# A change to a kernel

A Trainium2 kernel in raw Bass. Each change is traced through the code before it is run; then its result is given, and at the end why.

## The inputs

From the reference program:

~~~python
D_MODEL = 1024
BATCH = 1
SEQ = 1024
DEPTH = 1
RET_HEADS = 4
RET_HEAD_DIM = D_MODEL // 2 // RET_HEADS
RET_WIDTH = RET_HEADS * RET_HEAD_DIM
RET_CHUNK = 128
DN_HEADS = 4
DN_HEAD_DIM = D_MODEL // 2 // DN_HEADS
DN_WIDTH = DN_HEADS * DN_HEAD_DIM
DN_CHUNK = 64
CONV_WIDTH = 4
ROPE_THETA = 10000.0
N_GROUPS = 4
EXPERTS_PER_GROUP = 8
N_EXPERTS = N_GROUPS * EXPERTS_PER_GROUP
TOP_K = 2
D_EXPERT = D_MODEL // 2
N_MOD = 6
NORM_EPS = 1e-6
IN_COLS = 4 * RET_WIDTH + 4 * DN_WIDTH + 2 * DN_HEADS
GRID_W = 64
NA_HEAD_DIM = 64
NA_WIDTH = D_MODEL // 2
NA_HEADS = NA_WIDTH // NA_HEAD_DIM
NA_KH = 8
NA_KW = 16
GLA_HEADS = 4
GLA_VAL_WIDTH = D_MODEL - NA_WIDTH
GLA_DV = GLA_VAL_WIDTH // GLA_HEADS
GLA_DK = GLA_DV // 2
GLA_KEY_WIDTH = GLA_HEADS * GLA_DK
GLA_GATE_RANK = 16
GLA_GATE_NORM = 16.0
GLA_CHUNK = 64
D_MIX = NA_WIDTH + GLA_VAL_WIDTH
D_FF = 4 * D_MODEL
D_IN = sum(IN_SPLITS)
EPS = 1e-6
_drawn_inputs = setup_inputs
def setup_inputs(seed=0):
    out = dict(first_inputs(seed))
    for name, value in second_inputs(seed + 1).items():
        if name != "x":
            out[name + "_2"] = value
    return out
def setup_inputs(seed=0):
    import zlib
    import numpy as np
    out = dict(_drawn_inputs(seed))
    spreads = {}
    factors = {'dn_norm_w': 3.976,
     'norm2_w': 2.831,
     'b_group': 3.707,
     'b_expert': 5.624,
     'final_norm_w': 4.217,
     'ln_mix_g_2': 3.141,
     'na_rpb_2': 143.125,
     'gla_gate_bias_fwd_2': 4.309,
     'gla_gate_bias_bwd_2': 4.503,
     'gla_norm_g_2': 20.675,
     'ln_ff_g_2': 10.845,
     'ln_final_g_2': 21.625}
    for name, (base, spread) in spreads.items():
        noise = np.random.default_rng([zlib.crc32(name.encode()), seed]).standard_normal(out[name].shape)
        drawn = base * np.exp(spread * noise) if base else spread * noise
        out[name] = __import__('jax').numpy.asarray(drawn.astype(out[name].dtype))
    for name, factor in factors.items():
        out[name] = (out[name] * factor).astype(out[name].dtype)
    return out
~~~

## The kernel

This version passes the check below. Parts that the changes do not touch are left out, as marked.

~~~python
import itertools
import math
from collections import namedtuple
from contextlib import ExitStack
import numpy as np
import concourse.bass as bass
from concourse import mybir
F32 = mybir.dt.float32
I32 = mybir.dt.int32
U32 = mybir.dt.uint32
ALU = mybir.AluOpType
ACT = mybir.ActivationFunctionType
AX = mybir.AxisListType
ds = bass.ds
P = 128
T = 1024
D = 1024
NT = T // P
NK = D // P
# ... lines 20 to 25 left out
DC = 64
GROUPS, PER_GROUP = 4, 8
NE = GROUPS * PER_GROUP
DE = D // 2
FULLS = 2 * T // (P // 2 + 1)
BLOCKS = FULLS + NE // 2
ROWS, W = 16, 64
KH, KW = 8, 16
# ... lines 34 to 42 left out
KEPT = 6 * P + 2 + 8 + W
EARLY_AT, TABLES_AT, A_AT, N_AT, U_AT = 3584, 11136, 11904, 11904 + 32 * KB, 11904 + 64 * KB
# ... lines 45 to 78 left out
        m.inc = (sem, step)
# ... lines 80 to 83 left out
    def up(self):
        self.made += 1
        return Mark(self.sem, self.made * self.step, self.step)
    def now(self):
        return Mark(self.sem, self.made * self.step, self.step)
    def __call__(self, n):
        return Mark(self.sem, (self.base + n) * self.step, self.step)
class Program:
    def __init__(self, nc, ctx, io):
        self.nc, self.ctx, self.io, self.signals, self.named = nc, ctx, io, {}, {}
        self.spare, self.count = {1: [], 16: []}, 0
        self.V, self.A, self.G = self.flag("vector_order"), self.flag("scalar_order"), self.flag("gpsimd_order")
        self.barrier = Signal(nc.alloc_semaphore("barrier"), "barrier")
    def flag(self, name, step=1, new=False):
        if name not in self.signals:
            was = None if new else next((x for x in self.spare[step] if x.name == name), None) or (self.spare[step][0] if self.spare[step] else None)
            if was is None:
                self.count += 1
                self.signals[name] = Signal(self.nc.alloc_semaphore(f"{name}_{self.count}"), name, step, alone=new)
# ... lines 103 to 106 left out
    def on(self, names, loads="", gathers="", way=""):
        names, loads, gathers = names.split(), loads.split(), gathers.split()
        made = [self.flag(n + way) for n in names] + [self.flag(n + way, 16) for n in loads] + [self.flag(n + way, 16, new=True) for n in gathers]
        return namedtuple("Signals", names + loads + gathers)(*made)
    def retire(self, signals):
        for signal in signals:
            self.signals.pop(signal.name)
            if not signal.alone:
                self.spare[signal.step].append(signal)
    def area(self, name, shape, dtype=F32):
        self.named[name] = self.named.get(name, 0) + 1
        return self.nc.sbuf_tensor(f"{name}_{self.named[name]}", list(shape), dtype)
# ... lines 119 to 138 left out
def wide(ap, axis, n):
    shape = list(ap.shape)
    shape.insert(axis, n)
    return ap.unsqueeze(axis).broadcast_to(shape)
# ... lines 143 to 160 left out
def spread(dram, n, parts=P):
    return bass.AP(dram.tensor, dram.offset, [[0, parts], [1, n]])
def heads(ap, d=DH):
    return ap.rearrange("p (h d) -> p h d", d=d)
def transposes(k, bank, src, n=4):
    for h in range(n):
        t = k.nc.tensor.transpose(bank[:, h * P:(h + 1) * P], src[:, h * P:(h + 1) * P], k.c("ident"))
# ... lines 168 to 175 left out
def front_at(kb):
    return N_AT + int(kb * KB)
# ... lines 178 to 196 left out
def front_ada_load(k, s, b, q):
# ... lines 198 to 200 left out
    rows = k.io["w_ada"][q % NK * P:(q % NK + 1) * P, q // NK * 2 * D:(q // NK + 1) * 2 * D]
# ... lines 202 to 205 left out
def front_sync(k, s, b):
    sy, io = k.nc.sync, k.io
# ... lines 208 to 213 left out
    for n, got in enumerate((s.x_got_0, s.x_got_1, s.x_got_2, s.x_got_3)):
        rows = io["x"][2 * n * P:2 * (n + 1) * P, :].rearrange("(m p) c -> p m c", p=P)
# ... lines 216 to 223 left out
    for at, parts in ((2, range(11, 14)), (3, range(14, 20))):
# ... lines 225 to 246 left out
    v, V = k.nc.vector, k.V
# ... lines 248 to 289 left out
def front_turned_vector(k, s, hT, affine, i):
    v = k.nc.vector
    v.wait_ge(*s.turned_1(i + 1))
    for f in range(4, NK):
        src = k.bank[5 + 2 * (i % 2)][:, (f - 4) * P:(f - 3) * P]
        v.tensor_scalar(hT[:, f, i * P:(i + 1) * P], src, affine[:, 0, f:f + 1], affine[:, 1, f:f + 1], ALU.mult, ALU.add).then_inc(*s.half_1_out.up().inc)
def front_turned_scalar(k, s, hT, affine, i):
    a = k.nc.scalar
    a.wait_ge(*s.turned_0(i + 1))
    for f in range(4):
        src = k.bank[4 + 2 * (i % 2)][:, f * P:(f + 1) * P]
# ... lines 301 to 381 left out
    for at, bank in (((2 * D, 5), (2 * D + BANK, 6), (5 * D, 7)), ((5 * D + BANK, 4),))[n]:
        pe.matmul(k.bank[bank][:, :], k.c("ones"), b.acc[:, at:at + BANK], start=True, stop=True).then_inc(*s.rest_made.up().inc)
def rotary_vector(k, s, b):
    v, V = k.nc.vector, k.V
    two_pi = 2.0 * np.pi
    parts, rest = [], two_pi
# ... lines 388 to 392 left out
    ang, cnt, red = b.ang[:, :, :], b.cnt[:, :, :], b.red[:, :, :]
# ... lines 394 to 397 left out
    for n, turn in enumerate((0.0, 0.25)):
# ... lines 399 to 404 left out
        src = ang
        for part in parts:
            v.wait_ge(*V.now())
            v.scalar_tensor_tensor(red, cnt, -float(part), src, ALU.mult, ALU.add).then_inc(*V.up().inc)
            src = red
# ... lines 410 to 434 left out
def retention_sync(k, s, zero, y_rows, rpb_rows, conv_s, conv_b):
    sy = k.nc.sync
    sy.dma_start(rpb_rows, wide(k.io["rpb"], 2, W)).then_inc(*s.rpb_spread.up().inc)
    sy.wait_ge(*s.zeroed(2))
    rows = y_rows.rearrange("(p b) (r c) -> p (b r) c", p=P, c=P)
# ... lines 440 to 471 left out
    v, V = k.nc.vector, k.V
    gamma = [1.0 - 2.0 ** (-5.0 - h) for h in range(RH)]
    bank = k.bank[3 * n:3 * n + 3]
# ... lines 475 to 540 left out
def retention_scalar(k, s, b, f, retT, n):
    a = k.nc.scalar
    bank = k.bank[3 * n:3 * n + 3]
    for i in range(n, NT, 2):
# ... lines 545 to 556 left out
        src = bank[2][:, :].rearrange("p (h t) -> p h t", h=RH)
# ... lines 558 to 561 left out
    bank = k.bank[3 * n:3 * n + 3]
# ... lines 563 to 625 left out
    sy, io = k.nc.sync, k.io
# ... lines 627 to 646 left out
def near_bias_scalar(k, s, b, rpb_rows):
    RW = 2 * W - 1
    for h in range(NAH):
        src = bass.AP(rpb_rows.tensor, rpb_rows.offset + h * (2 * KH - 1) * W * RW + W - 1, [[RW - 1, W], [W * RW, 2 * KH - 1], [1, W]])
# ... lines 651 to 661 left out
def thin_projection(k, w, xT, rows, bank):
    for f in range(NK):
        for h in range(2):
            t = k.nc.tensor.matmul(k.bank[bank + h][thin_side(h, rows), :], w[:, f, :], xT[:, f, h * BANK:(h + 1) * BANK], start=f == 0, stop=f == NK - 1)
    return t
# ... lines 667 to 741 left out
    v, V = k.nc.vector, k.V
# ... lines 743 to 786 left out
def delta_conv_gpsimd(k, s, b, dtok, z, d):
# ... lines 788 to 792 left out
    for j in range(12):
        rows = dtok[:, :, j * P:(j + 1) * P]
# ... lines 795 to 843 left out
def delta_vector(k, one, s, b, d, dtok, z, state, n):
    v, V = k.nc.vector, k.V
    bank = delta_banks(k, n)
    U, X, R, o = b.gb, b.qT, b.kT, b.B
    yield from pause(n * DELTA_LAG)
    for c in range(NT // STREAMS):
# ... lines 850 to 871 left out
        v.tensor_tensor(heads(b.dec), heads(b.B), wide(k.c("level1"), 1, RH), ALU.mult).then_inc(*m.inc)
        v.wait_ge(*m)
        mu = s.U_ready.up()
        v.scalar_tensor_tensor(heads(U), heads(b.dec), -1.0, wide(k.c("ident"), 1, RH), ALU.mult, ALU.add).then_inc(*mu.inc)
# ... lines 876 to 878 left out
        v.scalar_tensor_tensor(heads(X), heads(bank[0][:, :]), -1.0, wide(k.c("ident"), 1, RH), ALU.mult, ALU.add).then_inc(*mx.inc)
        yield
        for level in range(1, TOP + 1):
            yield from pause(3)
            if level < TOP:
# ... lines 884 to 886 left out
                v.tensor_tensor(X, X, bank[(level + 1) % 2][:, :], ALU.subtract).then_inc(*mx.inc)
# ... lines 888 to 903 left out
        v.tensor_reduce(b.ss, heads(b.at), AX.X, ALU.add).then_inc(*s.sums_ready.up().inc)
# ... lines 905 to 910 left out
def delta_scalar(k, s, b, deltaT, n):
    a = k.nc.scalar
    bank = delta_banks(k, n)
    Y, vn, o, sq = b.eg, b.qT, b.B, b.at
    yield from pause(n * DELTA_LAG)
    for c in range(NT // STREAMS):
# ... lines 917 to 945 left out
        src = bank[0][:, :].rearrange("p (h t) -> p h t", h=RH)
        a.activation(deltaT[:, :, i * P:(i + 1) * P], src, ACT.Copy).then_inc(*s.mix_out.up().inc)
        yield
def delta_gpsimd(k, s, b, d, dtok, n):
    g = k.nc.gpsimd
    BM = (b.dec, b.kb)
    yield from pause(n * DELTA_LAG)
    for c in range(NT // STREAMS):
# ... lines 954 to 957 left out
        g.tensor_tensor(heads(b.gb), wide(k.c("until"), 1, RH), wide(d.gl[:, i, :], 2, P), ALU.mult).then_inc(*s.spread.up().inc)
        g.tensor_tensor(heads(b.kb), heads(krow), wide(d.beta[:, i, :], 2, DH), ALU.mult).then_inc(*s.spread.up().inc)
        yield from pause(4)
        g.wait_ge(*s.exps(2 * (c + 1)))
        g.tensor_tensor(heads(b.dec), heads(b.dec), wide(k.c("until"), 1, RH), ALU.mult).then_inc(*s.scaled.up().inc)
        yield from pause(2)
        g.wait_ge(*s.turned(4 * c + 2))
        g.wait_ge(*s.spread(2 * (c + 1)))
        g.tensor_tensor(heads(krow), heads(krow), wide(d.etail[:, i, :], 2, DH), ALU.mult).then_inc(*s.scaled.up().inc)
# ... lines 967 to 971 left out
        g.tensor_tensor(heads(BM[1]), heads(b.B), wide(k.c("level2"), 1, RH), ALU.mult).then_inc(*s.BM_next.up().inc)
        yield from pause(2)
        for level in range(1, TOP + 1):
            yield
            if level < TOP:
                g.wait_ge(*s.BX_made(TOP * c + level))
                g.tensor_tensor(heads(BM[(level + 1) % 2]), heads(b.B), wide(k.c(f"level{LEVELS[level + 1]}"), 1, RH), ALU.mult).then_inc(*s.BM_next.up().inc)
# ... lines 979 to 983 left out
def delta_tensor(k, one, s, b, dtok, state, n):
    pe = k.nc.tensor
    bank = delta_banks(k, n)
    BM, U, X, Y, R, vn, o = (b.dec, b.kb), b.gb, b.qT, b.eg, b.kT, b.qT, b.B
    yield from pause(n * DELTA_LAG)
    for c in range(NT // STREAMS):
        i = STREAMS * c + n
        row = dtok[:, i, :]
        yield
        pe.wait_ge(*s.spread(2 * c + 1))
# ... lines 994 to 999 left out
        transposes(k, bank[1], row[:, 0:BANK]).then_inc(*s.turned.up().inc)
        yield
        pe.wait_ge(*s.dec_shifted(c + 1))
        transposes(k, bank[0], row[:, BANK:2 * BANK]).then_inc(*s.turned.up().inc)
        yield
        pe.wait_ge(*s.gated(2 * c + 1))
        pe.wait_ge(*s.spread(2 * (c + 1)))
# ... lines 1007 to 1022 left out
        for level in range(1, TOP + 1):
            pe.wait_ge(*s.BM_next(TOP * c + level))
            pe.wait_ge(*s.X_ready(TOP * c + level))
            for h in range(RH):
                t = pe.matmul(bank[level % 2][:, head(h)], BM[level % 2][:, head(h)], X[:, head(h)], start=True, stop=True)
# ... lines 1028 to 1053 left out
        for h in range(RH):
            pe.matmul(bank[1][:, head(h)], row[:, BANK + h * P:BANK + (h + 1) * P], vn[:, head(h)], start=True, stop=True)
# ... lines 1056 to 1064 left out
def residual_areas(k, gate1):
    f = front_at
    return Residual([k.at(f"w_mixed{h}", f(16 * h), P, NK, BANK) for h in range(2)], [k.at(f"x_mixed{m}", f(32 + 4 * m), P, D) for m in range(NT)],
                    [k.at(f"xn_mixed{n}", f(64 + 4 * n), P, D) for n in range(2)], [k.at(f"gated{n}", f(72 + 2 * n), P, BANK) for n in range(4)],
                    k.at("ss_mixed", f(80), P, NT), gate1)
def residual_signals(k):
    return k.on("out_made rows_gated x_added squared eps_added rstd xn_ready turned_0 turned_1 half_0_out half_1_out",
                "w_got_0 w_got_1 x_got_0 x_got_1 x_got_2 x_got_3 x_stored xn_stored_0 xn_stored_1", way="_res")
def residual_prefetch(k, s, b, delta_s):
    sy = k.nc.sync
    for h, (got, tiles) in enumerate(((s.w_got_0, (0, 1, 2)), (s.w_got_1, (2, 3, 4, 5)))):
        for i in tiles:
# ... lines 1077 to 1094 stand in the diff
        sy.wait_ge(*s.xn_ready(m + 1))
        sy.dma_start(xn_out[m * P:(m + 1) * P, :], b.xn[m % 2][:, :]).then_inc(*(s.xn_stored_0, s.xn_stored_1)[m % 2].up().inc)
# ... lines 1097 to 1102 stand in the diff
        for h in range(2):
            if m == 0:
                pe.wait_ge(*(s.w_got_0, s.w_got_1)[h](1))
            if m >= 2:
                pe.wait_ge(*s.rows_gated(2 * (m - 2) + h + 1))
            for f in range(NK):
                mixed = retT[:, f, m * P:(m + 1) * P] if f < RH else deltaT[:, f - RH, m * P:(m + 1) * P]
                t = pe.matmul(k.bank[2 * (m % 2) + h][:, :], mixed, b.w[h][:, f, :], start=f == 0, stop=f == NK - 1)
            t.then_inc(*s.out_made.up().inc)
        if m:
            residual_turn(k, s, b, m - 1)
# ... lines 1114 to 1123 left out
def residual_vector(k, s, b, hT, affine):
    v = k.nc.vector
    for m in range(NT + 1):
# ... lines 1127 to 1133 left out
        if m:
            v.wait_ge(*s.turned_1(m))
            for f in range(4, NK):
                src = k.bank[5 + 2 * ((m - 1) % 2)][:, (f - 4) * P:(f - 3) * P]
                v.tensor_scalar(hT[:, f, (m - 1) * P:m * P], src, affine[:, 2, f:f + 1], affine[:, 3, f:f + 1], ALU.mult, ALU.add).then_inc(*s.half_1_out.up().inc)
# ... lines 1139 to 1150 left out
def residual_scalar(k, s, b, hT, affine):
    a = k.nc.scalar
    for m in range(NT + 1):
        if m < NT:
            x, xn, ss = b.x[m][:, :], b.xn[m % 2][:, :], b.ss[:, m:m + 1]
            a.wait_ge(*s.x_added(2 * (m + 1)))
            if m >= 2:
                a.wait_ge(*s.turned_1(m - 1))
                a.wait_ge(*(s.xn_stored_0, s.xn_stored_1)[m % 2](m // 2))
            a.activation(xn, x, ACT.Square, scale=D ** -0.5, accum_out=ss).then_inc(*s.squared.up().inc)
            a.wait_ge(*s.squared(m + 1))
            a.wait_ge(*s.rstd(m + 1))
            a.activation(xn, x, ACT.Copy, scale=ss).then_inc(*s.xn_ready.up().inc)
        if m:
            a.wait_ge(*s.turned_0(m))
# ... lines 1166 to 1194 stand in the diff
        at += -at % 32
        made = k.at(f"{stage}_{name}", at, P, *shape, dt=dt)
# ... lines 1197 to 1207 stand in the diff
        t = pe.transpose(k.bank[6 * (m // 4)][:, m * NL:(m + 1) * NL], b.lT[side, m * P:(m + 1) * P], k.c("ident")[side, side])
    t.then_inc(*s.logits_made.up().inc)
    pe.wait_ge(*s.chosen_ready(1))
    flat = lambda ap: ap.rearrange("p m e -> p (m e)")
# ... lines 1212 to 1217 stand in the diff
            t = pe.matmul(k.bank[3][:, 0:BLOCKS], (b.hp0, b.hp1)[j][:, :], (b.hb0, b.hb1)[j][:, :], start=n + j == 0, stop=n + j == NT)
            t.then_inc(*s.places_read.up().inc)
def route_scalar(k, s, b):
    a = k.nc.scalar
    for h in range(2):
        side = thin_side(h, NL)
        a.wait_ge(*s.columns_made(1))
        a.activation(b.lT[side, h * BANK:(h + 1) * BANK], k.bank[4 + h][side, :], ACT.Copy).then_inc(*s.columns_out.up().inc)
    a.wait_ge(*s.group_shifted(1))
# ... lines 1227 to 1236 stand in the diff
        v.wait_ge(*V.now())
        if n == 0:
            v.tensor_tensor(b.sel[:, :, :], src, pick, ALU.mult).then_inc(*V.up().inc)
        else:
            v.tensor_tensor(b.both[:, :, 0:PER_GROUP], src, pick, ALU.mult).then_inc(*V.up().inc)
            v.wait_ge(*V.now())
            v.tensor_tensor(b.sel[:, :, :], b.sel[:, :, :], b.both[:, :, 0:PER_GROUP], ALU.add).then_inc(*V.up().inc)
    v.tensor_scalar(a2, ixf[:, :, 0:1].squeeze(2), float(PER_GROUP), None, ALU.mult).then_inc(*V.up().inc)
    v.wait_ge(*V.now())
    for n in range(NT):
        v.max(top[:, n, :], b.sel[:, n, :]).then_inc(*V.up().inc)
    v.wait_ge(*V.now())
    for n in range(NT):
        v.max_index(ix[:, n, :], top[:, n, :], b.sel[:, n, :]).then_inc(*V.up().inc)
    v.wait_ge(*V.now())
    v.tensor_copy(ixf[:, :, 0:2], ix[:, :, 0:2]).then_inc(*V.up().inc)
    v.wait_ge(*V.now())
    v.tensor_tensor(ixf[:, :, 0:2], ixf[:, :, 0:2], wide(a2, 2, 2), ALU.add).then_inc(*V.up().inc)
    v.wait_ge(*V.now())
    v.tensor_tensor(a2, top[:, :, 1:2].squeeze(2), top[:, :, 0:1].squeeze(2), ALU.subtract).then_inc(*s.ratio_ready.up().inc)
    v.wait_ge(*s.ratio_exp(1))
    v.scalar_tensor_tensor(a3, a2, 1.0, a1, ALU.add, ALU.mult).then_inc(*V.up().inc)
    v.wait_ge(*V.now())
    v.reciprocal(gates[:, :, 0:1].squeeze(2), a3).then_inc(*V.up().inc)
    v.wait_ge(*V.now())
    v.tensor_tensor(gates[:, :, 1:2].squeeze(2), gates[:, :, 0:1].squeeze(2), a2, ALU.mult).then_inc(*V.up().inc)
    for j in range(2):
        v.tensor_tensor(b.hot[:, j], wide(k.c("row")[:, 0:NE], 1, NT), ixf[:, :, j:j + 1].broadcast_to([P, NT, NE]), ALU.is_equal).then_inc(*V.up().inc)
    v.wait_ge(*V.now())
    v.tensor_tensor(b.both[:, :, :], b.hot[:, 0], b.hot[:, 1], ALU.add).then_inc(*V.up().inc)
    v.memset(b.earlier[:, 0, :], 0.0).then_inc(*V.up().inc)
    for n in range(NT):
        v.wait_ge(*V.now())
        m = s.chosen_ready.up() if n == NT - 1 else V.up()
        v.tensor_tensor(b.earlier[:, n + 1, :], b.earlier[:, n, :], b.both[:, n, :], ALU.add).then_inc(*m.inc)
    known = route_blocks_vector(k, s, b, experts)
    route_places_vector(k, s, b, where)
    for n in range(NT):
        for j in range(2):
            at = 2 * n + j
            if at >= 2:
                v.wait_ge(*s.places_read(at - 1))
            v.tensor_scalar((b.hp0, b.hp1)[j][:, :], k.c("row"), b.row_of[:, n, j:j + 1], None, ALU.is_equal).then_inc(*V.up().inc)
            v.tensor_scalar((b.hb0, b.hb1)[j][:, :], k.c("row")[:, 0:BLOCKS], b.blk_of[:, n, j:j + 1], k.c("token")[:, n:n + 1],
                            ALU.is_equal, ALU.mult).then_inc(*s.places_ready.up().inc)
    v.wait_ge(*s.places_read(2 * NT))
# ... lines 1283 to 1297 stand in the diff
    v.wait_ge(*V.now())
    for n in range(NT):
        v.max(top[:, n, :], gp[:, n, :]).then_inc(*V.up().inc)
    v.wait_ge(*V.now())
    for n in range(NT):
        v.max_index(ix[:, n, :], top[:, n, :], gp[:, n, :]).then_inc(*V.up().inc)
    v.wait_ge(*V.now())
    v.tensor_copy(ixf[:, :, 0:1], ix[:, :, 0:1]).then_inc(*V.up().inc)
    v.tensor_tensor(gp[:, :, 0:GROUPS], gp[:, :, 0:GROUPS], top[:, :, 0:1].broadcast_to([P, NT, GROUPS]), ALU.subtract).then_inc(*s.group_shifted.up().inc)
    v.wait_ge(*s.group_exp(1))
    v.tensor_reduce(b.a1[:, :], gp[:, :, 0:GROUPS], AX.X, ALU.add).then_inc(*V.up().inc)
# ... lines 1309 to 1315 stand in the diff
    v.memset(b.upto1[:, :, 0:16], 0.0).then_inc(*V.up().inc)
    v.wait_ge(*V.now())
    v.tensor_tensor(b.cnt[:, :, :], b.low[:, :].unsqueeze(2).broadcast_to([P, NE, NT]), wide(k.c("steps"), 1, NE), ALU.is_gt).then_inc(*V.up().inc)
    v.wait_ge(*V.now())
    full, half = b.upto0[:, 0, 16:], b.upto0[:, 1, 16:]
    v.tensor_reduce(full, b.cnt[:, :, :], AX.X, ALU.add).then_inc(*V.up().inc)
    v.wait_ge(*V.now())
    v.scalar_tensor_tensor(b.left[:, :], full, -float(P), rows, ALU.mult, ALU.add).then_inc(*V.up().inc)
    v.tensor_scalar(b.whole[:, :], full, float(P), None, ALU.mult).then_inc(*V.up().inc)
    v.wait_ge(*V.now())
    v.tensor_scalar(half, b.left[:, :], 0.0, None, ALU.is_gt).then_inc(*V.up().inc)
    v.wait_ge(*V.now())
    v.tensor_copy(b.first[:, :, :], b.upto0[:, :, 16:]).then_inc(*V.up().inc)
    for n, d in enumerate((1, 2, 4, 8, 16)):
        src, dst = ((b.upto0, b.upto1), (b.upto1, b.upto0))[n % 2]
        v.wait_ge(*V.now())
        v.tensor_tensor(dst[:, :, 16:], src[:, :, 16:], src[:, :, 16 - d:16 - d + NE], ALU.add).then_inc(*V.up().inc)
# ... lines 1333 to 1350 stand in the diff
    ranks = k.bank[1][:, 0:NT * NE].rearrange("p (m e) -> p m e", m=NT)
    in_full, in_half, place = b.lines[:, 0, :], b.lines[:, 1, :], b.place[:, :, :]
    v.tensor_scalar(in_half, b.first[:, 1, :], float(P // 2), float(FULLS * P), ALU.mult, ALU.add).then_inc(*V.up().inc)
    v.tensor_tensor(place, ranks, wide(b.whole[:, :], 1, NT), ALU.is_lt).then_inc(*V.up().inc)
    v.wait_ge(*V.now())
    v.tensor_tensor(in_half, in_half, b.whole[:, :], ALU.subtract).then_inc(*V.up().inc)
    v.wait_ge(*V.now())
    v.scalar_tensor_tensor(in_full, b.first[:, 0, :], float(P), in_half, ALU.mult, ALU.subtract).then_inc(*V.up().inc)
    v.wait_ge(*V.now())
    v.tensor_tensor(place, place, wide(in_full, 1, NT), ALU.mult).then_inc(*V.up().inc)
    v.wait_ge(*V.now())
    v.tensor_tensor(place, place, wide(in_half, 1, NT), ALU.add).then_inc(*V.up().inc)
    v.wait_ge(*V.now())
    v.tensor_tensor(place, place, ranks, ALU.add).then_inc(*V.up().inc)
    for j in range(2):
        v.wait_ge(*V.now())
        v.tensor_tensor(b.w2[:, :, :], place, b.hot[:, j], ALU.mult).then_inc(*V.up().inc)
        v.wait_ge(*V.now())
        v.tensor_reduce(b.pos[:, :, j:j + 1].squeeze(2), b.w2[:, :, :], AX.X, ALU.add).then_inc(*V.up().inc)
    v.wait_ge(*V.now())
    v.tensor_copy(where[:, :, :], b.pos[:, :, :]).then_inc(*V.up().inc)
    v.wait_ge(*V.now())
    v.tensor_scalar(b.parts[:, 0], where[:, :, :], P - 1, None, ALU.bitwise_and).then_inc(*V.up().inc)
    v.tensor_scalar(b.parts[:, 1], where[:, :, :], 7, None, ALU.logical_shift_right).then_inc(*V.up().inc)
    v.wait_ge(*V.now())
    v.tensor_copy(b.row_of[:, :, :], b.parts[:, 0]).then_inc(*V.up().inc)
    v.tensor_copy(b.blk_of[:, :, :], b.parts[:, 1]).then_inc(*V.up().inc)
    v.wait_ge(*V.now())
Experts = namedtuple("Experts", "w1 w3 w2 rows idx xsT act hid hidT y")
ROWS_AHEAD = 6
SETS = 3
def experts_units():
    units, load = [], 0
    for g in range(FULLS):
        for column, pair in ((g, False), (FULLS + g, True)):
            if g < NE // 2 or not pair:
# ... lines 1387 to 1389 left out
UNITS = experts_units()
UNIT_OF_LOAD = [u for u, (_, loads, _) in enumerate(UNITS) for _ in loads]
def experts_pass(k, scale, shift, tokens, experts, known, xn, ys, indices, begin_next):
    n_at = lambda kb: N_AT + kb * KB
    sets = [[k.at(f"e_w{j}_{n}", n_at(48 * n + 16 * j), P, NK, DE) for j in range(2)] + [k.at(f"e_w2_{n}", n_at(48 * n + 32), P, DE // P, D)] for n in range(SETS)]
    b = Experts(*([w[j] for w in sets] for j in range(3)), [k.at(f"e_rows{n}", A_AT + 4 * n * KB, P, D) for n in range(ROWS_AHEAD)],
                k.at("e_idx", n_at(158), P, BLOCKS + 1, 8, dt=U32),
                [k.at(f"e_xsT{n}", n_at(144 + 4 * n), P, NK, P) for n in range(2)], k.at("e_act", n_at(152), P, DE), k.at("e_hid", n_at(154), P, DE),
                k.at("e_hidT", n_at(156), P, DE), [k.at(f"e_y{n}", A_AT + (24 + 4 * n) * KB, P, D) for n in range(2)])
    s = k.on("idx_ready up_made half_0_turned hid_turned half_1_turned down_made silu_ready hidT_out half_0_out y_out_a hid_ready half_1_out y_out_v",
             "up_loaded_0 up_loaded_1 up_loaded_2 gate_loaded_0 gate_loaded_1 gate_loaded_2 down_loaded_0 down_loaded_1 down_loaded_2 y_stored_0 y_stored_1",
             "rows_got_0 rows_got_1 rows_got_2 rows_got_3 rows_got_4 rows_got_5")
    experts_sync(k, s, b, experts, known)
    experts_gpsimd(k, s, b, tokens, experts, xn, indices)
    experts_tensor(k, s, b, experts)
    experts_scalar(k, s, b, experts, scale, shift, ys)
    experts_vector(k, s, b, experts, scale, shift)
# ... lines 1407 to 1414 left out
def used_blocks(engine, experts):
    at = FULLS + NE
    return [engine.value_load(experts[0:1, at + n:at + n + 1], min_val=0, max_val=(NE, NE, 2 * NE)[n]) for n in range(3)]
# ... lines 1418 to 1420 left out
def unit_used(used, unit):
    column, _, pair = unit
    return used[1] > 2 * (column - FULLS) if pair else used[0] > column
def experts_loaded(s):
    return (s.up_loaded_0, s.up_loaded_1, s.up_loaded_2), (s.gate_loaded_0, s.gate_loaded_1, s.gate_loaded_2), (s.down_loaded_0, s.down_loaded_1, s.down_loaded_2)
def experts_sync(k, s, b, experts, known):
    sy = k.nc.sync
    sy.wait_ge(*known)
    used = used_blocks(sy, experts)
# ... lines 1430 to 1433 left out
def experts_load_group(k, s, b, experts, used, at):
    sy = k.nc.sync
# ... lines 1436 to 1441 left out
    with sy.Else():
        first = UNITS[at][1][0]
# ... lines 1444 to 1449 left out
def experts_load(k, s, b, experts, used, u):
    sy, io = k.nc.sync, k.io
    up, gate, down = experts_loaded(s)
# ... lines 1453 to 1455 left out
    which = [sy.value_load(experts[0:1, table:table + 1], min_val=0, max_val=NE - 1) for table in tables]
    for load, e in zip(loads, which):
# ... lines 1458 to 1462 left out
        rows = lambda w: io[w][ds(e, 1)].squeeze(0).rearrange("(p k) f -> p k f", p=P)
        sy.dma_start(b.w1[n][:, :, :], rows("w1"), cond=there, bounds_check="skip_entire_dma").then_inc(*up[n].up().inc)
        sy.dma_start(b.w3[n][:, :, :], rows("w3"), cond=there, bounds_check="skip_entire_dma").then_inc(*gate[n].up().inc)
    for load, e in zip(loads, which):
# ... lines 1467 to 1470 left out
        rows = io["w2"][ds(e, 1)].squeeze(0).rearrange("(k p) f -> p k f", p=P)
        sy.dma_start(b.w2[n][:, :, :], rows, cond=there, bounds_check="skip_entire_dma").then_inc(*down[n].up().inc)
def experts_rows_got(s):
    return (s.rows_got_0, s.rows_got_1, s.rows_got_2, s.rows_got_3, s.rows_got_4, s.rows_got_5)
def experts_gpsimd(k, s, b, tokens, experts, xn, indices):
    g = k.nc.gpsimd
    used = used_blocks(g, experts)
    g.tensor_copy(b.idx[:, :, 0:1].squeeze(2), tokens[:, :]).then_inc(*s.idx_ready.up().inc)
# ... lines 1479 to 1510 left out
        t = k.nc.tensor.transpose(k.bank[half][:, q * P:(q + 1) * P], b.rows[at % ROWS_AHEAD][:, f:f + D - NK + 1:NK], k.c("ident"))
# ... lines 1512 to 1528 left out
def experts_matmul(pe, out, xT, weights, start, stop):
    if len(weights) == 1:
        return pe.matmul(out, xT, weights[0], start=start, stop=stop)
    for h, w in enumerate(weights):
        tokens = slice(h * P // 2, (h + 1) * P // 2)
# ... lines 1534 to 1537 left out
    (up, gate, down), got = experts_loaded(s), experts_rows_got(s)
# ... lines 1539 to 1601 left out
def experts_rows_out(k, s, b, n, half, scale, shift):
    for q in range(4):
        f = half * 4 + q
        dst, src = b.xsT[n][:, f, :], k.bank[half][:, q * P:(q + 1) * P]
# ... lines 1606 to 1773 left out
    v, V, n = k.nc.vector, k.V, i % 2
# ... lines 1775 to 1870 left out
    sy, io = k.nc.sync, k.io
# ... lines 1872 to 1874 left out
    for n, way in enumerate(("fwd", "bwd")):
# ... lines 1876 to 1897 left out
        bank = k.bank[(m + 2) % 6]
# ... lines 1899 to 1961 left out
    sy, io = k.nc.sync, k.io
# ... lines 1963 to 1973 left out
    for lo, n, src in ((0, NT, near.val_even[W:P, 0:NT, :]), (W, NT - 1, near.val_even[0:W, 1:NT, :])):
# ... lines 1975 to 1979 left out
        bank = k.bank[6 + u % 2]
# ... lines 1981 to 2016 left out
def gla_vector(k, s, other, b, qkvr, oacc, n):
    v, V = k.nc.vector, k.V
    bank = k.bank[3 * n:3 * n + 3]
# ... lines 2020 to 2022 left out
    for r in range(NT):
        i, c, fin = (NT - 1 - r if n else r), r + 1, r - NT // 2
        row = qkvr[:, i, :]
# ... lines 2026 to 2084 left out
    bank = k.bank[3 * n:3 * n + 3]
# ... lines 2086 to 2129 left out
def gla_tensor(k, s, b, qkvr, la, n):
    pe = k.nc.tensor
    bank = k.bank[3 * n:3 * n + 3]
# ... lines 2133 to 2136 left out
    for r in range(NT):
# ... lines 2138 to 2168 left out
        for p in range(2):
            cols = slice(p * 2 * DV, (p + 1) * 2 * DV)
            for q in range(2):
                rows = slice(q * DC, (q + 1) * DC)
# ... lines 2173 to 2178 left out
        for j, q in enumerate(gla_halves(n)):
            rows = slice(q * DC, (q + 1) * DC)
# ... lines 2181 to 2229 left out
    v, V, sc, st = k.nc.vector, k.V, b.sc[n], b.st[n]
# ... lines 2231 to 2260 left out
    pe, bank = k.nc.tensor, k.bank[n]
# ... lines 2262 to 2294 left out
def out_prefetch(k, s, b):
    for h, got in enumerate((s.w_got_0, s.w_got_1)):
        rows = k.io["w_out_2"][:, h * BANK:(h + 1) * BANK].rearrange("(k p) c -> p k c", p=P)
# ... lines 2298 to 2301 left out
    sy = k.nc.sync
# ... lines 2303 to 2336 left out
def out_vector(k, s, b):
    v = k.nc.vector
    for m in range(NT + 1):
# ... lines 2340 to 2346 left out
        if m:
            v.wait_ge(*s.turned_1(m))
            for f in range(4, NK):
                src = k.bank[5 + 2 * ((m - 1) % 2)][:, (f - 4) * P:(f - 3) * P]
                v.tensor_scalar(b.hT[:, f, (m - 1) * P:m * P], src, b.cols[:, 3, f:f + 1], None, ALU.mult).then_inc(*s.half_1_out.up().inc)
# ... lines 2352 to 2355 left out
def out_scalar(k, s, b):
    a = k.nc.scalar
    for m in range(NT + 1):
# ... lines 2359 to 2367 left out
        if m:
            a.wait_ge(*s.turned_0(m))
            for f in range(4):
                src = k.bank[4 + 2 * ((m - 1) % 2)][:, f * P:(f + 1) * P]
                a.activation(b.hT[:, f, (m - 1) * P:m * P], src, ACT.Identity, scale=b.cols[:, 3, f:f + 1]).then_inc(*s.half_0_out.up().inc)
# ... lines 2373 to 2383 left out
    sy = k.nc.sync
# ... lines 2385 to 2394 left out
    hT = out_b.hT
# ... lines 2396 to 2423 left out
def mlp_tensor(k, s, b, out_s, out_b, hT):
# ... lines 2425 to 2433 left out
    for half in range(2):
        rows = (2, 3, 0, 1)
        split = NF - LAST if half else NF
        order = [(f, n) for f in range(split) for n in rows] + [(f, n) for n in rows for f in range(split, NF)]
        for f, n in order:
# ... lines 2439 to 2445 left out
            for h in range(2):
                if f == 0 and half:
                    pe.wait_ge(*s.x_added(2 * rows.index(n) + h + 1))
# ... lines 2449 to 2455 left out
def mlp_scalar(k, s, b, out_s, x_dram, hT, out):
# ... lines 2457 to 2464 left out
    a.dma_start(b.norm_w[:, :], spread(k.io["ln_final_g_2"], D)).then_inc(*s.norm_got.up().inc)
# ... lines 2466 to 2498 left out
def load_constants(k, kept, early, cols):
    s = k.on("", "constants_loaded")
    k.nc.sync.dma_start(kept[:, :], k.io["constants"][:, 0:KEPT]).then_inc(*s.constants_loaded.up().inc)
    k.nc.sync.dma_start(early[:, :], k.io["constants"][:, KEPT:]).then_inc(*s.constants_loaded.up().inc)
# ... lines 2503 to 2505 left out
    k.retire(s)
def build(nc, io, out):
    with ExitStack() as ctx:
        k = Program(nc, ctx, io)
        sb = lambda name, *shape, dt=F32: ctx.enter_context(k.area(name, shape, dt))
        k.bank = [ctx.enter_context(nc.psum_tensor(f"bank{n}", [P, BANK], F32)) for n in range(8)]
        table = shape_constants()
        ends = np.cumsum([a.shape[1] for a in table.values()]).tolist()
        kept, early = k.at("consts", 0, P, KEPT), k.at("early_consts", EARLY_AT, P, ends[-1] - KEPT)
        constant = {name: kept[:, end - a.shape[1]:end] if end <= KEPT else early[:, end - a.shape[1] - KEPT:end - KEPT] for (name, a), end in zip(table.items(), ends)}
        k.c = lambda name: constant[name]
        dram = lambda name, *shape: nc.dram_tensor(name, list(shape), F32, kind="Internal").ap()
        xn_rows, y_rows = dram("xn_rows", T, D), dram("y_rows", BLOCKS * P, D)
        x_rows = [dram(f"x_rows{n}", T, D) for n in range(3)]
        rpb_rows, bias_rows = dram("rpb_rows", NAH, 2 * KH - 1, W, 2 * W - 1), dram("bias_rows", P, PAIRS, (2 * KH - 1) * W)
        cols = k.at("cols", KEPT * 4 + 24, P, 5, NK)
        load_constants(k, kept, early, cols)
        hT = k.at("hT", A_AT, P, NK, T)
        affine, gates = k.at("affine", TABLES_AT, P, 4, NK), k.at("gates", TABLES_AT + 128, P, NT, 2)
        where, tokens = k.at("where", TABLES_AT + 192, P, NT, 2, dt=U32), k.at("tokens", TABLES_AT + 256, P, BLOCKS + 1, dt=U32)
        experts = k.at("experts", TABLES_AT + 480, P, FULLS + NE + 3, dt=I32)
        affine_rows = k.at("affine_rows", U_AT + 132 * KB, P, 2, NK)
        gate2 = k.at("gate2", U_AT + 127 * KB + KB // 2, P, D)
        b, conv_b = front_areas(k), delta_conv_areas(k)
        z, retT, deltaT = k.at("z", front_at(106), P, NT, BANK), k.at("retT", front_at(140), P, RH, T), k.at("deltaT", front_at(124), P, RH, T)
        dtok, d, res_b = k.at("dtok", front_at(0), P, NT, 3 * BANK), delta_gates(k), residual_areas(k, b.gate1)
        ret_s, wz = retention_signals(k), k.at("w_z", front_at(124), P, NK, BANK)
        front(k, b, hT, affine, affine_rows, cols, gate2, ret_s, wz)
        conv_s = delta_conv_signals(k)
        retention(k, ret_s, b, hT, retT, z, wz, y_rows, rpb_rows, conv_s, conv_b)
# ... lines 2536 to 2543 stand in the diff
        decay_prefetch(k, decay_s, decay_b)
        near = near_areas(k)
        mix(k, mix_s, mix_b, x_rows[0], x_rows[1], y_rows)
        decay(k, decay_s, decay_b, mix_s, mix_b.nT)
        near_s = gla(k, mix_s, mix_b, decay_s, decay_b, bias_rows, near)
        k.retire(mix_s + decay_s + experts_s)
        out_s, out_b = out_signals(k), out_areas(k, near, mix_b.qkvr, cols)
        mlp_s, mlp_b = mlp_signals(k), mlp_areas(k)
        out_prefetch(k, out_s, out_b)
        neighbourhood(k, near_s, near)
        out_sync(k, out_s, out_b, mlp_s, mlp_b, x_rows[1], x_rows[2])
# ... lines 2555 to 2558 left out
        mlp(k, mlp_s, mlp_b, out_s, out_b, x_rows[2], out)
def arrays_of(inputs):
# ... lines 2561 to 2563 left out
    io = {n: a[n][0] for n in ("x", "w_ada", "w_in", "w_out", "w_group", "w_expert", "w1", "w3", "w2",
# ... lines 2565 to 2571 left out
    for n, src in (("a_log", "a_log"), ("dt_bias", "dt_bias"), ("dn_norm_w", "dn_norm_w"), ("b_group", "b_group"),
                   ("b_expert", "b_expert"), ("final_norm_w", "final_norm_w"), ("ln_final_g_2", "ln_final_g_2"),
                   ("gla_norm_g", "gla_norm_g_2"), ("gate_bias_fwd", "gla_gate_bias_fwd_2"), ("gate_bias_bwd", "gla_gate_bias_bwd_2")):
        io[n] = vec(src)
# ... lines 2576 to 2586 left out
    io = {n: nc.dram_tensor(f"in_{n}", a.shape, mybir.dt.from_np(a.dtype), kind="ExternalInput").ap() for n, a in arrays.items()}
# ... lines 2588 to 2591 left out
~~~

## The check

Each version is built for the chip and then run in the instruction-level simulator with its race detector on. The run must end, and the outputs must be finite and agree with the reference within bounds. A version can fail by a data race, a semaphore race, a deadlock, NaN or inf, wrong values, a read of memory that it has not written, or a refusal by the build. The simulator fills memory that was never written with NaN and refuses most reads of bytes that still belong to an earlier tile.

## Change 1, to the kernel above

~~~diff
--- before.py
+++ after.py
@@ -1077,18 +1077,20 @@
             sy.wait_ge(*delta_s[i % STREAMS].o_made(i // STREAMS + 1))
         sy.dma_start(b.w[h][:, :, :], k.io["w_out"][:, h * BANK:(h + 1) * BANK].rearrange("(k p) c -> p k c", p=P)).then_inc(*got.up().inc)
 def residual(k, s, b, retT, deltaT, hT, affine, x_out, xn_out):
-    residual_sync(k, s, b, x_out, xn_out)
+    route_w = residual_sync(k, s, b, x_out, xn_out)
     residual_vector(k, s, b, hT, affine)
     residual_gpsimd(k, s, b)
     residual_scalar(k, s, b, hT, affine)
     residual_tensor(k, s, b, retT, deltaT)
     k.meet()
     k.retire(s)
+    return route_w
 def residual_sync(k, s, b, x_out, xn_out):
     sy = k.nc.sync
     for n, got in enumerate((s.x_got_0, s.x_got_1, s.x_got_2, s.x_got_3)):
         for m in (2 * n, 2 * n + 1):
             sy.dma_start(b.x[m][:, :], k.io["x"][m * P:(m + 1) * P, :]).then_inc(*got.up().inc)
+    route_w = route_prefetch(k)
     for m in range(NT):
         sy.wait_ge(*s.x_added(2 * (m + 1)))
         sy.dma_start(x_out[m * P:(m + 1) * P, :], b.x[m][:, :]).then_inc(*s.x_stored.up().inc)
@@ -1097,6 +1099,7 @@
     sy.wait_ge(*s.x_stored(NT))
     for n in range(2):
         sy.wait_ge(*(s.xn_stored_0, s.xn_stored_1)[n](NT // 2))
+    return route_w
 def residual_tensor(k, s, b, retT, deltaT):
     pe = k.nc.tensor
     for m in range(NT):
@@ -1166,29 +1169,31 @@
             for f in range(4):
                 src = k.bank[4 + 2 * ((m - 1) % 2)][:, f * P:(f + 1) * P]
                 a.activation(hT[:, f, (m - 1) * P:m * P], src, ACT.Identity, scale=affine[:, 2, f:f + 1], bias=affine[:, 3, f:f + 1]).then_inc(*s.half_0_out.up().inc)
-Route = namedtuple("Route", "wr br lg eq gp top ix ixf sel hot both a1 a2 a3 earlier cnt low left upto0 upto1 first lines whole blk ef place w2 row_of blk_of parts hp0 hp1 hb0 hb1 pos lT")
+Route = namedtuple("Route", "lg eq gp top ix ixf sel hot both a1 a2 a3 earlier cnt low left upto0 upto1 first lines whole blk ended ef place w2 row_of blk_of parts hp0 hp1 hb0 hb1 pos lT")
 NL = GROUPS + NE
-def route(k, h2T, gates, where, tokens, experts):
+def route(k, w, h2T, gates, where, tokens, experts):
     early, late = packed(k, "route", N_AT), packed(k, "route", N_AT + 144 * KB)
-    b = Route(early("w", NK, NL), early("b", NL), early("logits", NT, NL), early("eq", NT, NE), early("gp", NT, 8), early("top", NT, 8), early("ix", NT, 8, dt=U32),
+    b = Route(early("logits", NT, NL), early("eq", NT, NE), early("gp", NT, 8), early("top", NT, 8), early("ix", NT, 8, dt=U32),
               early("ixf", NT, 8), early("sel", NT, PER_GROUP), late("hot", 2, NT, NE), early("both", NT, NE), late("a1", NT), late("a2", NT), late("a3", NT),
               early("earlier", NT + 1, NE), early("cnt", NE, NT), early("low", NE), early("left", NE), early("upto0", 2, NE + 16), early("upto1", 2, NE + 16),
-              late("first", 2, NE), late("lines", 2, NE), late("whole", NE), early("blk", FULLS + NE, NE), early("ef", FULLS + NE), late("place", NT, NE),
+              late("first", 2, NE), late("lines", 2, NE), late("whole", NE), early("blk", 2, NE), early("ended", 2), early("ef", FULLS + NE), late("place", NT, NE),
               late("w2", NT, NE), late("row_of", NT, 2), late("blk_of", NT, 2), late("parts", 2, NT, 2, dt=U32), late("hp0", P), late("hp1", P), late("hb0", BLOCKS),
               late("hb1", BLOCKS), late("pos", NT, 2), early("lT", T))
-    s = k.on("columns_made columns_out logits_made group_shifted group_exp ratio_ready ratio_exp chosen_ready ranks_made places_ready places_read",
-             "w_group_loaded w_expert_loaded b_group_loaded b_expert_loaded")
-    sy, io = k.nc.sync, k.io
-    sy.dma_start(b.wr[:, :, 0:GROUPS], io["w_group"].rearrange("(k p) c -> p k c", p=P)).then_inc(*s.w_group_loaded.up().inc)
-    sy.dma_start(b.wr[:, :, GROUPS:], io["w_expert"].rearrange("(k p) c -> p k c", p=P)).then_inc(*s.w_expert_loaded.up().inc)
-    sy.dma_start(b.br[:, 0:GROUPS], spread(io["b_group"], GROUPS)).then_inc(*s.b_group_loaded.up().inc)
-    sy.dma_start(b.br[:, GROUPS:], spread(io["b_expert"], NE)).then_inc(*s.b_expert_loaded.up().inc)
-    route_tensor(k, s, b, h2T)
+    s = k.on("columns_made columns_out logits_made group_shifted group_exp ratio_ready ratio_exp chosen_ready ranks_made places_ready places_read counted listed")
+    route_tensor(k, s, w, b, h2T)
     route_scalar(k, s, b)
-    known = route_vector(k, s, b, gates, where, tokens, experts)
+    known = route_vector(k, s, w, b, gates, where, tokens, experts)
     k.meet(sync=False)
-    k.retire(s)
+    k.retire(s + w[0])
     return known
+def route_prefetch(k):
+    s, area = k.on("", "w_group_loaded w_expert_loaded b_group_loaded b_expert_loaded", way="_route"), packed(k, "route", front_at(84))
+    sy, io, wr, br = k.nc.sync, k.io, area("w", NK, NL), area("b", NL)
+    sy.dma_start(wr[:, :, 0:GROUPS], io["w_group"].rearrange("(k p) c -> p k c", p=P)).then_inc(*s.w_group_loaded.up().inc)
+    sy.dma_start(wr[:, :, GROUPS:], io["w_expert"].rearrange("(k p) c -> p k c", p=P)).then_inc(*s.w_expert_loaded.up().inc)
+    sy.dma_start(br[:, 0:GROUPS], spread(io["b_group"], GROUPS)).then_inc(*s.b_group_loaded.up().inc)
+    sy.dma_start(br[:, GROUPS:], spread(io["b_expert"], NE)).then_inc(*s.b_expert_loaded.up().inc)
+    return s, wr, br
 def packed(k, stage, at):
     def area(name, *shape, dt=F32):
         nonlocal at
@@ -1197,11 +1202,11 @@
         at += 4 * math.prod(shape)
         return made
     return area
-def route_tensor(k, s, b, h2T):
+def route_tensor(k, s, w, b, h2T):
     pe = k.nc.tensor
-    pe.wait_ge(*s.w_group_loaded(1))
-    pe.wait_ge(*s.w_expert_loaded(1))
-    thin_projection(k, b.wr, h2T, NL, 4).then_inc(*s.columns_made.up().inc)
+    pe.wait_ge(*w[0].w_group_loaded(1))
+    pe.wait_ge(*w[0].w_expert_loaded(1))
+    thin_projection(k, w[1][:, :, :], h2T, NL, 4).then_inc(*s.columns_made.up().inc)
     for m in range(NT):
         side = thin_side(m // 4, NL)
         pe.wait_ge(*s.columns_out(m // 4 + 1))
@@ -1212,6 +1217,9 @@
     pe.matmul(k.bank[1][:, 0:NT * NE], k.c("before"), flat(b.both[:, :, :]), start=True, stop=False)
     pe.matmul(k.bank[1][:, 0:NT * NE], k.c("ones"), flat(b.earlier[:, 0:NT, :]), start=False, stop=True)
     pe.matmul(k.bank[2][:, 0:NE], k.c("ones"), b.earlier[:, NT, :], start=True, stop=True).then_inc(*s.ranks_made.up().inc)
+    pe.wait_ge(*s.counted(1))
+    pe.matmul(k.bank[4][0:1, 0:FULLS], b.ended[:, 0:1], k.c("ident")[:, 0:FULLS], start=True, stop=True)
+    pe.matmul(k.bank[4][0:1, FULLS:FULLS + NE], b.ended[:, 1:2], k.c("ident")[:, 0:NE], start=True, stop=True).then_inc(*s.listed.up().inc)
     for n in range(NT):
         for j in range(2):
             pe.wait_ge(*s.places_ready(2 * n + j + 1))
@@ -1227,10 +1235,10 @@
     a.activation(b.gp[:, :, 0:GROUPS], b.gp[:, :, 0:GROUPS], ACT.Exp).then_inc(*s.group_exp.up().inc)
     a.wait_ge(*s.ratio_ready(1))
     a.activation(b.a2[:, :], b.a2[:, :], ACT.Exp).then_inc(*s.ratio_exp.up().inc)
-def route_vector(k, s, b, gates, where, tokens, experts):
+def route_vector(k, s, w, b, gates, where, tokens, experts):
     v, V = k.nc.vector, k.V
     lg, gp, top, ix, ixf, a1, a2, a3 = b.lg, b.gp, b.top, b.ix, b.ixf, b.a1[:, :], b.a2[:, :], b.a3[:, :]
-    route_groups_vector(k, s, b)
+    route_groups_vector(k, s, w, b)
     for n in range(GROUPS):
         src = lg[:, :, GROUPS + n * PER_GROUP:GROUPS + (n + 1) * PER_GROUP]
         pick = b.eq[:, :, n:n + 1].broadcast_to([P, NT, PER_GROUP])
@@ -1283,15 +1291,15 @@
     v.tensor_copy(tokens[:, 0:BLOCKS], k.bank[3][:, 0:BLOCKS]).then_inc(*V.up().inc)
     v.memset(tokens[:, BLOCKS:], 0).then_inc(*V.up().inc)
     return known
-def route_groups_vector(k, s, b):
+def route_groups_vector(k, s, w, b):
     v, V = k.nc.vector, k.V
     lg, gp, top, ix, ixf = b.lg, b.gp, b.top, b.ix, b.ixf
     v.wait_ge(*s.logits_made(1))
-    v.wait_ge(*s.b_group_loaded(1))
-    v.wait_ge(*s.b_expert_loaded(1))
+    v.wait_ge(*w[0].b_group_loaded(1))
+    v.wait_ge(*w[0].b_expert_loaded(1))
     for h in range(2):
         src = k.bank[6 * h][:, 4 * h * NL:4 * (h + 1) * NL].rearrange("p (m e) -> p m e", e=NL)
-        v.tensor_tensor(lg[:, 4 * h:4 * h + 4, :], src, wide(b.br[:, :], 1, 4), ALU.add).then_inc(*V.up().inc)
+        v.tensor_tensor(lg[:, 4 * h:4 * h + 4, :], src, wide(w[2][:, :], 1, 4), ALU.add).then_inc(*V.up().inc)
     v.memset(gp[:, :, :], NEG).then_inc(*V.up().inc)
     v.wait_ge(*V.now())
     v.tensor_copy(gp[:, :, 0:GROUPS], lg[:, :, 0:GROUPS]).then_inc(*V.up().inc)
@@ -1309,7 +1317,7 @@
     v.tensor_tensor(b.eq[:, :, 0:GROUPS], wide(k.c("row")[:, 0:GROUPS], 1, NT), ixf[:, :, 0:1].broadcast_to([P, NT, GROUPS]), ALU.is_equal).then_inc(*V.up().inc)
 def route_blocks_vector(k, s, b, experts):
     v, V = k.nc.vector, k.V
-    rows, row = k.bank[2][:, 0:NE], k.c("row")
+    rows = k.bank[2][:, 0:NE]
     v.wait_ge(*s.ranks_made(1))
     v.tensor_scalar(b.low[:, :], rows, -float(P // 2), None, ALU.add).then_inc(*V.up().inc)
     v.memset(b.upto0[:, :, 0:16], 0.0).then_inc(*V.up().inc)
@@ -1333,18 +1341,18 @@
     total = dst[:, :, 16:]
     v.wait_ge(*V.now())
     v.tensor_tensor(b.first[:, :, :], total, b.first[:, :, :], ALU.subtract).then_inc(*V.up().inc)
-    v.tensor_tensor(b.blk[:, 0:FULLS, :], wide(total[:, 0, :], 1, FULLS), row[:, 0:FULLS].unsqueeze(2).broadcast_to([P, FULLS, NE]), ALU.is_le).then_inc(*V.up().inc)
-    v.tensor_tensor(b.blk[:, FULLS:, :], wide(total[:, 1, :], 1, NE), row[:, 0:NE].unsqueeze(2).broadcast_to([P, NE, NE]), ALU.is_le).then_inc(*V.up().inc)
-    v.wait_ge(*V.now())
-    v.tensor_reduce(b.ef[:, :], b.blk[:, :, :], AX.X, ALU.add).then_inc(*V.up().inc)
+    v.tensor_scalar(b.blk[:, :, :], total, k.c("token")[:, 0:1], None, ALU.is_le).then_inc(*V.up().inc)
+    v.wait_ge(*V.now())
+    v.tensor_reduce(b.ended[:, :], b.blk[:, :, :], AX.X, ALU.add).then_inc(*s.counted.up().inc)
     v.tensor_copy(experts[:, FULLS + NE:FULLS + NE + 2], total[:, :, NE - 1:NE].squeeze(2)).then_inc(*V.up().inc)
     v.scalar_tensor_tensor(b.a3[:, 0:1], total[:, 0, NE - 1:NE], 2.0, total[:, 1, NE - 1:NE], ALU.mult, ALU.max).then_inc(*V.up().inc)
     v.wait_ge(*V.now())
-    v.tensor_scalar(b.ef[:, :], b.ef[:, :], float(NE - 1), None, ALU.min).then_inc(*V.up().inc)
+    v.wait_ge(*s.listed(1))
+    v.tensor_scalar(b.ef[0:1, :], k.bank[4][0:1, 0:FULLS + NE], float(NE - 1), None, ALU.min).then_inc(*V.up().inc)
     v.tensor_copy(experts[:, FULLS + NE + 2:], b.a3[:, 0:1]).then_inc(*V.up().inc)
     v.wait_ge(*V.now())
     known = V.up()
-    v.tensor_copy(experts[:, 0:FULLS + NE], b.ef[:, :]).then_inc(*known.inc)
+    v.tensor_copy(experts[0:1, 0:FULLS + NE], b.ef[0:1, :]).then_inc(*known.inc)
     return known
 def route_places_vector(k, s, b, where):
     v, V = k.nc.vector, k.V
@@ -2536,8 +2544,8 @@
         delta_conv(k, conv_s, conv_b, hT, dtok, z, d, rpb_rows, bias_rows)
         res_s = residual_signals(k)
         delta(k, hT, dtok, z, d, deltaT, res_s, res_b)
-        residual(k, res_s, res_b, retT, deltaT, hT, affine, x_rows[0], xn_rows)
-        known = route(k, hT, gates, where, tokens, experts)
+        route_w = residual(k, res_s, res_b, retT, deltaT, hT, affine, x_rows[0], xn_rows)
+        known = route(k, route_w, hT, gates, where, tokens, experts)
         mix_s, mix_b, decay_s, decay_b = mix_signals(k), mix_areas(k, cols, gates, where, gate2), decay_signals(k), decay_areas(k)
         experts_s = experts_pass(k, affine_rows[:, 0, :], affine_rows[:, 1, :], tokens, experts, known, xn_rows, y_rows,
                                  lambda: mix_indices(k, mix_s, mix_b), lambda: mix_prefetch(k, mix_s, mix_b, x_rows[0]))
~~~

### Trace

1. Hunks in diff order.
- `residual` and `residual_sync`: call `route_prefetch(k)` after the eight x loads and return its result.
- `Route` and `route`: drop `wr` and `br`, shrink `blk` to [2, NE], add `ended` [2], add signals `counted` and `listed`, retire `s + w[0]`.
- `route_prefetch`: four sync-queue DMAs into `route_w` and `route_b` at `front_at(84)`.
- `route_tensor`: reads `w[1]`; adds two matmuls into bank 4, row 0, columns 0:31 and 31:63.
- `route_vector` and `route_groups_vector`: read `w[0]` and `w[2]`.
- `route_blocks_vector`: per-partition compare, `ended`, a PSUM read of bank 4, and `experts[0:1, 0:63]` written in one partition.
- `build`: passes `route_w`.

2. Names. The 35 remaining `Route` fields, in order, are lg eq gp top ix ixf sel hot both a1 a2 a3 earlier cnt low left upto0 upto1 first lines whole blk ended ef place and so on to lT. The constructor gives logits through `whole`, then blk, ended, ef, place, with pos and lT last. They match. `row` is dropped in `route_blocks_vector`, and all of that body is printed without a further use. `on` takes `way="_route"` only for the flag names; the namedtuple fields stay plain, so `w[0].w_group_loaded` resolves. Two namedtuples added give a plain tuple, which `retire` iterates.

3. Does 84 KB hit a residual buffer? `route_w` is 8*36*4 = 1152 bytes and `route_b` 144, so the bytes run from 84 KB to about 85.3 KB. Residual has w at 0 to 32, x at 32 to 64, xn at 64 to 72, gated at 72 to 80, and ss at 80 KB plus 32 bytes. z starts at 106, deltaT at 124, retT at 140. There is no overlap among these. The address of `gate1`, which residual still reads, lies in `front_areas`, left out; it stays open.

4. Can the prefetch land while delta still uses 84 KB? The new DMAs sit behind `sy.dma_start(b.x[m][:, :], ...)`, which has no wait of its own. x tiles 0 to 3 cover 32 to 48 KB, and dtok is 8*1536*4 = 48 KB from 0, so dtok tiles 5 to 7 are overwritten there. The printed waits of `residual_prefetch` reach only tiles 0 to 5. The passing version therefore needs sync held at the end of `delta` by lines left out; the new loads come after the same point in sync's program, so they are issued after it. The printed text does not show what exactly that hold covers.

5. Does route's own packing reach 84 KB? Early areas: logits 1152, eq 1024, five of 256, both 1024, earlier 1152, cnt 1024, low and left 256, upto 768, blk 256, ended 8, ef 252, lT 4096, about 12 KB from N_AT. Late starts at 144 KB. Neither meets `route_w`.

6. Load visibility. PE waits `w[0].w_group_loaded(1)` and `w_expert_loaded(1)` before `thin_projection`; vector waits both bias loads before the add. Each load has its own semaphore, and the Trainium skill's DMA page says that only the full 16 means the data has landed; the marks use step 16. The semaphores may now come from `spare` lists retired before residual rather than after it; `base` in the mark accounts for earlier counts, though the lines that set it are left out.

7. Who overwrites `route_w` next? Set 1's `e_w2_1` occupies 80 to 96 KB. `experts_sync` first does `sy.wait_ge(*known)`. The PE read of w precedes columns_made, columns_out, logits_made and the vector chain to `known`; the bias read is on vector before `known`. This is ordered.

8. The counts. `total` is [P, 2, 32], equal in every partition because bank 2 is a ones-matmul. Before, ef[b] counted the e with total <= b along the free axis. Now `ended[p, j]` counts total[j, e] <= `token[p, 0]`. The definition of `token` is left out; `hb0` multiplies a one-hot by `token[:, n:n+1]` to form token ids, which gives n*128+p, so column 0 is p. At p = 0, 15 and 30 it matches row values 0, 15 and 30; the second half needs p up to 31. Both are below 128.

9. The turn. `matmul(bank[4][0:1, 0:31], ended[:, 0:1], ident[:, 0:31])` gives out[0, b] = sum over p of ended[p, 0]*ident[p, b] = ended[b, 0]. The second fills 31:63. The read is 31+32 = 63 columns, all written. Values are integers up to 32 times one, exact in fp32. Could the second `start=True` spoil the first result? The Trainium skill's PSUM page says that it clears bits, not data, over the bank; nothing accumulates afterwards, so columns 0:31 stay readable.

10. Is bank 4 free? Its last writer is `thin_projection`, and its reader is the scalar copy giving `columns_out`. PE waits `columns_out(1)` at m = 0 and `(2)` at m = 4 before logits. Logits use banks 0 and 6, ranks 1 and 2, places 3. Vector reads bank 4 only after `listed(1)`, carried by the second matmul, and the TensorE page says matmuls complete in program order. No other printed access in `route` touches bank 4 meanwhile.

11. Cycle check. PE: ranks_made, wait counted, list matmuls, listed, then places_ready. Vector: wait ranks_made, scans, reduce raising counted, two small ops, wait listed, known, then places. Neither wait needs anything behind the other. Scalar is not involved.

12. Vector neighbours. `blk` is written after the `V.now()` that covers the last scan step. The next `V.now()` precedes the reduce, so `blk` is complete. `ended` increments `counted` instead of V; its only reader is PE, which waits it. `ef[0:1]` is written with V, then `V.now()`, then the known copy reads `ef[0:1]`. The column-65 copy reads a3 after a `V.now()` that covers a3. `known` is the last V count, so the earlier experts columns are also landed. The operands are legal: a pointer scalar [P, 1] in SBUF, and one PSUM input at partition 0.

13. Partitions 1 to 127 of `experts[:, 0:63]` are no longer written. The printed readers are `value_load(experts[0:1, ...])` in `used_blocks` and `experts_load`; only row 0 is read. Readers in lines left out cannot be judged.

14. Weighing. No printed line gives a race, a cycle or a changed value. The riskiest new access is the early DMA write at 84 KB: it is placed behind the unguarded x loads, which already need delta finished, and `known` protects it from the expert loads. The remaining doubt is an unseen live buffer, `gate1` above all, which would give a race or wrong values. The forecast is a pass.

Verdict before the run: it passes the check (chance of passing: 80 in 100).

### Result

The version passed the check. It also gave the right result on a Trainium2 chip.

## Why change 1 passed

A near version failed with a data race:

~~~text
RaceCondition: Single-core race (core 0)
READ(route_a3_1_5486) without proper synchronization with prior op WRITE(route_a3_1_5486) which is DVE instruction #696, but this READ is only synchronized with DVE instructions through #694.
Prior Instruction I-5720 : DVE TensorScalarPtr out=[dt.float32@route_a3_1_5486_set:[[8, 128], [1, 1]]] in=[dt.float32@route_upto1_1_5492_set+47:[[96, 128], [1, 1]], 2, dt.float32@route_upto1_1_5492_set+95:[[96, 128], [1, 1]]] op0=AluOpType.mult reverse0=False op1=AluOpType.max reverse1=False apply_transpose=False is_tensor_scalar_addr=False is_scalar_tensor_tensor=True is_tensor_tensor_scan=False negate_second_output=False  update:S[vector_order_1]++1
[cut]
~~~

From that version to this one:

~~~diff
--- before.py
+++ after.py
@@ -1347,4 +1347,5 @@
     v.tensor_copy(experts[:, FULLS + NE:FULLS + NE + 2], total[:, :, NE - 1:NE].squeeze(2)).then_inc(*V.up().inc)
     v.scalar_tensor_tensor(b.a3[:, 0:1], total[:, 0, NE - 1:NE], 2.0, total[:, 1, NE - 1:NE], ALU.mult, ALU.max).then_inc(*V.up().inc)
+    v.wait_ge(*V.now())
     v.wait_ge(*s.listed(1))
     v.tensor_scalar(b.ef[0:1, :], k.bank[4][0:1, 0:FULLS + NE], float(NE - 1), None, ALU.min).then_inc(*V.up().inc)
~~~

One place easy to break was `b.a3[:, 0:1]`. `scalar_tensor_tensor` writes it with `V.up()`, and `v.tensor_copy(experts[:, FULLS + NE + 2:], b.a3[:, 0:1])` reads it two Vector instructions later. In this version `v.wait_ge(*V.now())`, kept ahead of `v.wait_ge(*s.listed(1))`, covers that write.

The near version lacks only that line. Its message names the write as DVE instruction #696, with op0 mult and op1 max on `route_a3_1_5486`, and says that the read is synchronized only through #694. The reader is not printed; likely it is that copy. #694 is likely the `tensor_reduce`: it raises `counted`, PE waits for that and raises `listed`, so `listed(1)` proves the reduce done but says nothing of the later `a3` write.

The rule comes from the message. The Trainium skill's VectorE page says that DRAIN does not make a same-engine read after write safe, and that AWS's compiler treats one as needing a semaphore; it also measured that one intervening Vector op removes the stale read, and one op, the `tensor_scalar` into `b.ef`, stands between here, so a chip might not show this fault. In the kernel before the change the same wait stood there and covered both the reduce and `a3`; the change moved the reduce to `counted`, so the wait now looks replaceable by `listed`. The near version's result on a chip is not run.

The trace in hindsight. The forecast was right. Step 12 decided it: "The column-65 copy reads a3 after a V.now() that covers a3" is exactly what the near version loses; 31 + 32 + 2 = 65 agrees. 

Left-out lines or guesses carried step 3 (`gate1`), step 4 (how sync is held at the end of `delta`), step 6 (`base`), step 8 (`token` column 0 being p) and step 13 (other readers of `experts`). The pass settles these for this build in the simulator, and the correct chip result agrees. Step 14 ranked the 84 KB prefetch as riskiest; the near run shows that the `a3` wait is also needed: without it the check fails.

To carry over. When a Vector result is rerouted through another engine and a new cross-engine wait is added beside an old same-engine one, list every write that the old wait covered. A write issued after the instruction that starts the round trip is not covered by its return.
